# A change to a kernel

A Trainium2 kernel in raw Bass. Each change is traced through the code before it is run; then its result is given, and at the end why.

## The inputs

From the reference program:

~~~python
D_MODEL = 1024
BATCH = 1
SEQ = 1024
DEPTH = 1
EPS = 1e-6
POOL_WINDOWS = (2, 4, 8, 16)
POOL_GROUP = D_MODEL // 8
POOL_WIDTH = len(POOL_WINDOWS) * POOL_GROUP
DIL_PAIRS = ((128, 1), (512, 4), (2048, 16))
DIL_HEADS_PER_GROUP = 4
DIL_HEADS = len(DIL_PAIRS) * DIL_HEADS_PER_GROUP
DIL_HEAD_DIM = 64
DIL_QKV_WIDTH = DIL_HEADS * DIL_HEAD_DIM
DIL_OUT_WIDTH = DIL_HEADS_PER_GROUP * DIL_HEAD_DIM
REL_BUCKETS = 32
REL_MAX_DIST = 2048
SB_HEADS = 4
SB_HEAD_DIM = 128
SB_WIDTH = SB_HEADS * SB_HEAD_DIM
SB_BLOCK = 128
S5_WIDTH = D_MODEL // 2
S5_CH = 16
S5_GROUPS = S5_WIDTH // S5_CH
S5_STATE = 64
FFN_HIDDEN = ((8 * D_MODEL + 3 * 256 - 1) // (3 * 256)) * 256
N_BRANCHES = 4
IN_WIDTH = POOL_WIDTH + 3 * DIL_QKV_WIDTH + 3 * SB_WIDTH + S5_WIDTH
BRANCH_WIDTHS = (POOL_WIDTH, DIL_OUT_WIDTH, SB_WIDTH, S5_WIDTH)
BRANCH_WIDTH = sum(BRANCH_WIDTHS)
DN_HEAD_DIM = 128
DN_WIDTH = D_MODEL // 2
DN_HEADS = DN_WIDTH // DN_HEAD_DIM
SHORT_CONV = 4
GLA_VAL_DIM = 128
def setup_inputs(seed=0):
    out = dict(first_inputs(seed))
    for name, value in second_inputs(seed + 1).items():
        if name != "x":
            out[name + "_2"] = value
    return out
def setup_inputs(seed=0):
    import zlib
    import numpy as np
    out = dict(_drawn_inputs(seed))
    spreads = {}
    factors = {'pool_scale': 3.018,
     's5_a_re': 200.0,
     's5_a_im': 62.72,
     's5_log_dt': 64.0,
     's5_b_re': 64.0,
     's5_b_im': 64.0,
     's5_c_re': 64.0,
     's5_c_im': 64.0,
     'ffn_norm_g': 2.955}
    for name, (base, spread) in spreads.items():
        noise = np.random.default_rng([zlib.crc32(name.encode()), seed]).standard_normal(out[name].shape)
        drawn = base * np.exp(spread * noise) if base else spread * noise
        out[name] = jnp.asarray(drawn.astype(out[name].dtype))
    for name, factor in factors.items():
        out[name] = (out[name] * factor).astype(out[name].dtype)
    return out
~~~

## The kernel

This version passes the check below. Parts that the changes do not touch are left out, as marked.

~~~python
import math
import numpy as np
import concourse.bass as bass
from concourse import mybir
from concourse.alu_op_type import AluOpType as ALU
F32 = mybir.dt.float32
F32R = mybir.dt.float32r
I32 = mybir.dt.int32
ACT = mybir.ActivationFunctionType
AXX = mybir.AxisListType.X
T = 1024
NEG = -1.0e30
# ... lines 13 to 34 left out
def shape_constants():
# ... lines 36 to 48 left out
    c["scanm"] = np.broadcast_to((np.arange(T) % 64 != 0).astype(np.float32), (128, T))
    c["tpos"] = np.broadcast_to(np.arange(T, dtype=np.float32), (128, T))
# ... lines 51 to 82 left out
        for ft in fts:
            plan.append((name, ft, k0, kt))
    def merge(b, kt, beside=()):
        for ft in range(9):
# ... lines 87 to 133 left out
    return PLAN[i][0].endswith(("_s12", "_s34"))
def last_sums(i):
    for j in range(i + 1, min(i + 4, len(PLAN))):
        if PLAN[j][0].endswith("_s34"):
            return j
def used_part(i):
    if i + 2 < len(PLAN) and PLAN[i + 2][0].endswith("_s34"):
        return slice(4, 8)
    return slice(0, PLAN[i][3])
TB = 4 * T
# ... lines 144 to 161 stand in the diff
    "hidden": "f1_h f2_h",
    "silu": "f1_silu f2_silu f2_tap hn_m",
    "sums_pool": "w_sum t_sum sv_w sv_c22 t1_add",
    "seven_pe": "sv_1 sv_5 sv_7",
    "seven_act": "sv_p1 sv_p5 t_hi",
    "seven_dve": "sv_u2 sv_u3 sv_c11 sv_c21 sv_c12 t_lo",
    "dil_pe": "dil_s dil_t dil_o",
    "dil_act": "dil_q dil_k dil_v dil_e dil_p",
    "dil_dve": "dil_sb dil_m dil_oc dil_vt",
    "sb_pe": "sb_s sb_e sb_o",
# ... lines 172 to 186 left out
class Signals:
    def __init__(self, new):
        self.new, self.sems, self.now, self.value, self.written = new, {}, {}, {}, False
    def count(self, kind, which, by):
        name = SEMAPHORE.get(kind, kind)
        n = self.now[name] = self.now.get(name, 0) + by
# ... lines 193 to 200 left out
    def give(self, kind, *which):
        return self.count(kind, which, 1)
    def land(self, kind, *which):
        return self.count(kind, which, 16)
    def at(self, kind, which):
        return SEMAPHORE.get(kind, kind), self.value[kind, which] if self.written else 0
class Counted:
    def then_inc(self, *a):
        return self
    def activation(self, *a, **k):
        return self
# ... lines 212 to 217 left out
    def matmul(self, *a, **k):
        return self
# ... lines 220 to 223 left out
    def preload_act_table_set(self, *a, **k):
        return self
    def reciprocal(self, *a, **k):
        return self
    def scalar_tensor_tensor(self, *a, **k):
        return self
# ... lines 230 to 233 left out
    def tensor_scalar(self, *a, **k):
        return self
    def tensor_tensor(self, *a, **k):
        return self
# ... lines 238 to 241 left out
class Engine:
    def __init__(self, e, signals, own):
        self.e, self.signals, self.own, self.n, self.past, self.products = e, signals, own, 0, {}, 0
    def wait_ge(self, kind, *which):
        if (kind, which) == (self.own, (0,)):
            return
        name, value = self.signals.at(kind, which)
        if value > self.past.get(name, 0):
            self.e.wait_ge(self.signals.sems[name], value)
            self.past[name] = value
# ... lines 252 to 257 left out
    def next_product(self, name, ft, k0=0):
# ... lines 259 to 265 left out
    def take(self, pe, ring, name, *until):
        p = ring[0]
        ring.append(ring.pop(0))
        for x in self.read_by.get(p, ()):
            pe.wait_ge(*x)
        self.read_by[p] = until
        self.place[name] = p
        return self.aps[p]
    def of(self, name):
        return self.aps[self.place[name]]
def build(nc, A, out, scr, spill, bsc, hid):
    from contextlib import ExitStack
    ctx = ExitStack()
    with ctx:
        sig = Signals(lambda kind: ctx.enter_context(nc.semaphore(kind)))
        give, land = sig.give, sig.land
        named = [0]
        def mem(name, addr, shape, dt=F32):
            named[0] += 1
            h = nc.alloc_sbuf_tensor_at(f"{name}_{named[0]}", list(shape), dt, offset=addr)
            return h[tuple(slice(None) for _ in shape)]
        def tile(name, addr, dt=F32):
            return mem(name, addr, [128, T], dt)
        PS = ctx.enter_context(nc.psum_tensor("PS", [128, 8, 512], F32))
# ... lines 290 to 292 left out
        bank = Pairs(banks)
# ... lines 294 to 299 left out
        ones = mem("ones", base + 2752, [128, 128])
# ... lines 301 to 305 left out
        base0 = ring_at + 9 * TB
# ... lines 307 to 332 left out
        def weights_lo(dve, i):
            ks = used_part(i)
            dve.wait_ge("w_hi", i)
            dve.e.tensor_tensor(wlos[i % RING][:, ks, :], raws[i % RING][:, ks, :],
                                whis[i % RING][:, ks, :].bitcast(F32), ALU.subtract).then_inc(*give("w_lo", i))
        def begin_sp(sp, name, ft, k0=0):
# ... lines 339 to 342 left out
        def begin_act(act, name, ft, k0=0):
# ... lines 344 to 347 left out
        def begin_dve(dve, name, ft, k0=0):
# ... lines 349 to 353 left out
        half = [slice(0, 512), slice(512, 1024)]
# ... lines 355 to 357 left out
        def half_steps(pe, i, ps, xs, hf, order=None, done=True):
# ... lines 359 to 397 left out
        def inverse_root(act, dst, src, n, signal, tables=True):
            if tables:
                act.e.preload_act_table_set("natural_log_exp_and_others")
            act.wait_ge("c_eps")
            act.e.activation(dst, src, ACT.Ln, scale=1.0 / n, bias=epsc).then_inc(*give(signal[0] + "_ln", *signal[1:]))
            act.wait_ge(signal[0] + "_ln", *signal[1:])
            act.e.activation(dst, dst, ACT.Exp, scale=-0.5).then_inc(*give(*signal))
        def hi_of(act, dst, src, *signal):
            act.e.copy(dst, src).then_inc(*give(*signal))
        def lo_of(dve, dst, src, hi, *signal):
            dve.e.tensor_tensor(dst, src, hi.bitcast(F32), ALU.subtract).then_inc(*give(*signal))
# ... lines 409 to 416 left out
        X = mem("x", heap, [128, 8, T])
# ... lines 418 to 441 left out
        def input_pe(pe):
            total = psum.take(pe, [2], "x_ss", ("xn_rstd_ln", 1))
            pe.wait_ge("c_ones")
            for k in range(8):
                pe.wait_ge("x_sq", k, 0)
                pe.e.matmul(total[:, half[0]], ones, xtmp[k % 3][:, half[0]], start=(k == 0), stop=(k == 7)).then_inc(*give("x_ss", k, 0))
# ... lines 448 to 450 left out
            for k in range(8):
                next(steps[0])
                next(steps[1])
                if 3 <= k < 7:
                    pe.wait_ge("x_add", k - 3)
                    pe.e.matmul(total[:, half[1]], ones, squared[2 * k - 6], start=(k == 3), stop=(k == 6)).then_inc(*give("x_ss", k - 3, 1))
# ... lines 457 to 459 left out
            for g in range(2):
                pe.e.matmul(rows[0:4, 512 * g:512 * g + 384], relb[:, 4 * g:4 * g + 4], hot[:, 384 * g:384 * g + 384], start=True, stop=True).then_inc(*give("bias_mm", g))
            rows = psum.take(pe, [2], "bias2", ("bias_row", 2))
            pe.e.matmul(rows[0:4, 0:384], relb[:, 8:12], hot[:, 768:1152], start=True, stop=True).then_inc(*give("bias_mm", 2))
            drive([half_steps(pe, i, ps, XNH, 1) for i, ps in first])
        def input_act(act):
            act.e.preload_act_table_set("natural_log_exp_and_others")
            def square(k, hf):
                act.wait_ge(f"away{k}", "x", 1) if hf else act.wait_ge(f"lane{k}", "x")
                if k >= 3 and not hf:
                    act.wait_ge("x_ss", k - 3, 0)
                into = squared[k] if hf else xtmp[k % 3][:, half[0]]
                act.e.activation(into, X[:, k, half[hf]], ACT.Square).then_inc(*give("x_sq", k, hf))
            def root(hf):
                act.wait_ge("x_ss", 3 if hf else 7, hf)
# ... lines 475 to 494 left out
        def input_dve(dve):
            dve.e.memset(ones, 1.0).then_inc(*give("c_ones"))
# ... lines 497 to 503 left out
            for hf in range(2):
                dve.wait_ge("xn_rstd", hf)
                for k in range(8):
# ... lines 507 to 513 left out
                    if 2 <= k < 6 and not hf:
                        j = k - 2
                        dve.wait_ge("x_sq", 2 * j + 1, 1)
# ... lines 517 to 519 left out
            for g in range(3):
                dve.wait_ge("bias_mm", g)
# ... lines 522 to 677 left out
        for hf in range(2):
# ... lines 679 to 825 left out
        def s5_act(act):
# ... lines 827 to 845 left out
            for hf in range(2):
# ... lines 847 to 866 left out
                act.e.activation(work[0], work[3], ACT.Sin, scale=2 * math.pi).then_inc(*give("s5_sin", hf, 0))
                act.wait_ge("s5_turn", hf, 1)
                act.e.activation(work[1], work[4], ACT.Sin, scale=2 * math.pi).then_inc(*give("s5_sin", hf, 1))
# ... lines 870 to 895 left out
        def s5_dve(dve):
# ... lines 897 to 899 left out
            for hf in range(2):
# ... lines 901 to 913 left out
                dve.e.scalar_tensor_tensor(flat4(y), flat4(y), -1.0, flat4(cltmp), ALU.mult, ALU.subtract).then_inc(*give("s5_cl", hf))
            dve.wait_ge("s5_cl", 1)
            dve.wait_ge("bsc")
            for hf in range(2):
# ... lines 918 to 930 left out
                dve.e.tensor_tensor(wr, wr, wt, ALU.subtract).then_inc(*give("s5_w", hf, 0))
# ... lines 932 to 960 left out
                dve.e.tensor_tensor(Q, P, Q, ALU.subtract).then_inc(*give("s5_turn", hf, 0))
# ... lines 962 to 965 left out
                dve.e.tensor_tensor(R, P, R, ALU.subtract).then_inc(*give("s5_turn", hf, 1))
# ... lines 967 to 991 left out
                dve.e.tensor_tensor(H[0][:, :, 1:128], v8(P)[:, :, 0:127], v8(R)[:, :, 0:127], ALU.subtract).then_inc(*give("s5_h", hf, 0))
# ... lines 993 to 1019 left out
        def cond_sp(sp, j0):
            adr, _ = COND[j0]
            def load(i):
# ... lines 1023 to 1025 left out
                sp.e.dma_start(adr[i % 3], A["w_ada"][k, :, j * T:(j + 1) * T]).then_inc(*land(f"adr{i % 3}", j0, i))
# ... lines 1027 to 1035 left out
        def cond_dve(dve, j0):
            adr, ada = COND[j0]
            for i in range(16):
# ... lines 1039 to 1047 left out
                if k == 7:
# ... lines 1049 to 1051 left out
                    dve.wait_ge("ada_mm", j)
# ... lines 1053 to 1058 left out
        def cond_pe(pe, j0):
            _, ada = COND[j0]
            for i in range(16):
                yield
                j = j0 + i // 8
                if i % 8 == 7:
# ... lines 1065 to 1070 left out
                    ins.then_inc(*give("ada_mm", j))
# ... lines 1072 to 1172 left out
        def early_act(act, gates, into, clear, tables=None):
# ... lines 1174 to 1222 left out
        def pool_mix_pe(pe, g):
# ... lines 1224 to 1229 left out
            ins.then_inc(*give("pool_mm", g))
# ... lines 1231 to 1241 left out
        def pool_mix_act(act, g):
            src = window_tiles(g)[3]
            act.wait_ge("pool_mm", g)
            act.e.activation(src[:, PADW:], psum.of(f"pmix{g}"), ACT.Identity, scale=vec("pool_s", g)).then_inc(*give("pool_y", g))
            act.wait_ge("pool_y", g)
            hi_of(act, Y[0][:, g, :], src[:, PADW:], "yp_hi", g)
        def pool_dve(dve):
# ... lines 1249 to 1253 left out
            for g in range(4):
# ... lines 1255 to 1273 left out
                dve.e.tensor_tensor(dst[:, PADW:], dst[:, PADW:], u[:, PADW:], ALU.subtract).then_inc(*give("pool_m", g, 2))
# ... lines 1275 to 1464 left out
        def dil_dve(dve):
# ... lines 1466 to 1504 left out
            dve.wait_ge("ada_mm", 3)
# ... lines 1506 to 1577 left out
        def combine_dve(dve, beside):
# ... lines 1579 to 1587 left out
            for g in range(3):
                dve.e.tensor_tensor(dE[:, g, :, :], m[g], dM, ALU.subtract).then_inc(*give("comb_e", g))
# ... lines 1590 to 1713 left out
        def sb_act(act):
            def scores(u):
# ... lines 1716 to 1722 left out
                act.e.activation(t1[:, cs], t1[:, cs], ACT.Exp, scale=-1.0).then_inc(*act.step())
# ... lines 1724 to 1801 left out
        def sb_dve(dve):
# ... lines 1803 to 1807 left out
            def parts(u):
# ... lines 1809 to 1811 left out
                dve.e.tensor_tensor(lo[:, cs], t2[:, cs], hi[:, cs].bitcast(F32), ALU.subtract).then_inc(*give("sb_lo", n))
# ... lines 1813 to 1908 left out
        def out_act(act):
# ... lines 1910 to 1913 left out
            for ft in range(8):
# ... lines 1915 to 1918 left out
                act.e.activation(sq_tmp if ft else sq_acc, X2[:, ft, :], ACT.Square).then_inc(*give("sq", ft))
                act.e.activation(HN[ft][0], X2[:, ft, :], ACT.Identity, scale=vec("ffn_g", ft)).then_inc(*give("hn_hi", ft))
                if ft >= 2:
                    scaled_act(act, ft - 2)
        def scaled_act(act, ft):
            act.wait_ge("hn_lo", ft)
            act.wait_ge(f"away{ft}", "x1")
            act.e.activation(X2[:, ft, :], X2[:, ft, :], ACT.Identity, scale=vec("ffn_g", ft)).then_inc(*give("hn_m", ft))
        def out_dve(dve):
# ... lines 1928 to 1930 left out
            def add_square(ft):
                dve.wait_ge("sq", ft)
                dve.wait_ge("sq_add", ft - 1) if ft > 1 else dve.wait_ge("sq", 0)
                dve.e.tensor_tensor(sq_acc, sq_acc, sq_tmp, ALU.add).then_inc(*give("sq_add", ft))
            for ft in range(8):
# ... lines 1936 to 1943 left out
                dve.e.scalar_tensor_tensor(HN[ft][1], X2[:, ft, :], vec("ffn_g", ft), HN[ft][0].bitcast(F32), ALU.mult, ALU.subtract).then_inc(*give("hn_lo", ft))
            return lambda: add_square(7)
        FPAD = 2
        PARTS = [(c, sum(FFN_CUT[:c]), n) for c, n in enumerate(FFN_CUT)]
        LAST = len(PARTS) - 1
# ... lines 1949 to 1970 left out
        GUV = [tile("guv", tmp_at + 8320 + (2 + n) * TB) for n in range(2)]
# ... lines 1972 to 2057 left out
        def ffn_pool(pool, f):
# ... lines 2059 to 2067 left out
            pool.e.tensor_tensor(m["11"], m["12"], m["11"], ALU.subtract).then_inc(*give("t_sum", f, 1))
            blocks(4, 0)
            blocks(4, 1)
            pool.e.tensor_tensor(m["12"], m["22"], m["12"], ALU.subtract).then_inc(*give("t_sum", f, 3))
            pool.wait_ge("t_sum", f, 1)
            pool.e.tensor_tensor(m["22"], m["22"], m["11"], ALU.subtract).then_inc(*give("t_sum", f, 2))
            pool.wait_ge("t_sum", f, 2)
            pool.e.tensor_tensor(m["21"], m["21"], m["22"], ALU.subtract).then_inc(*give("t_sum", f, 4))
            plain = PLAIN[f - 1]
            for i in range(plain, 23):
                n = PAIR[f][min(i, 21)]
                a, b, s = (raws[(n + x) % RING] for x in range(3))
                if i < 22:
# ... lines 2081 to 2085 left out
                    pool.e.tensor_tensor(s[:, 4:8, :], s[:, 0:4, :], a[:, 0:4, :], ALU.subtract).then_inc(*give("w_sum", n + 2))
                if i > plain:
                    results_pool(pool, f, i - 1, FUV[(i - 1) % 2][:, half[1]] if f == 1 else GSG[1][:, FPAD + 512:])
                if i < 22:
                    pool.wait_ge("w_lo", n)
                    pool.e.tensor_tensor(a[:, 0:4, :], a[:, 0:4, :], b[:, 0:4, :], ALU.subtract).then_inc(*pool.step())
                    pool.wait_ge("w_sum", n + 2)
                    pool.e.tensor_tensor(a[:, 4:8, :], a[:, 4:8, :], s[:, 4:8, :], ALU.subtract).then_inc(*give("w_sum", n + 3))
# ... lines 2094 to 2101 left out
        def sum_lo(dve, f, j):
            dve.wait_ge("t_hi", f, j)
            dve.e.tensor_tensor(TF[j][1], SUMS[f][SUM_AT[j]], TF[j][0].bitcast(F32), ALU.subtract).then_inc(*give("t_lo", f, j))
# ... lines 2105 to 2216 left out
        def ffn1_act(act):
# ... lines 2218 to 2225 left out
            act.wait_ge("f1_ss")
# ... lines 2227 to 2248 left out
            for c, k0, n in PARTS:
                for ft in range(16 if c == LAST else 8):
# ... lines 2251 to 2254 left out
                    if c == LAST:
# ... lines 2256 to 2258 left out
                        act.wait_ge("f1_x", LAST, k, hf)
# ... lines 2260 to 2263 left out
                        act.e.activation((tail_tmp if k else tail_sq)[:, half[hf]], X2[:, k, half[hf]], ACT.Square).then_inc(*give("t1_sq", k, hf))
        def tail_pool(pool):
            for hf in range(2):
                t = tail_sq[:, half[hf]]
                for k in range(1, 8):
                    pool.wait_ge("t1_sq", k, hf)
                    pool.wait_ge("t1_add", k - 1, hf) if k > 1 else pool.wait_ge("t1_sq", 0, hf)
                    pool.e.tensor_tensor(t, t, tail_tmp[:, half[hf]], ALU.add).then_inc(*give("t1_add", k, hf))
        def ffn1_dve(dve, before_root):
# ... lines 2273 to 2312 left out
            for c, k0, n in PARTS[:LAST]:
# ... lines 2314 to 2322 left out
            c, k0, n = PARTS[LAST]
            for hf in range(2):
                x, t = X2[:, :, half[hf]], tail_sum[hf]
                for ft in range(8):
# ... lines 2327 to 2330 left out
                    dve.wait_ge("f1_x", LAST - 1, ft)
                    dve.e.tensor_tensor(x[:, ft, :], psum.of(j)[:, half[hf]], x[:, ft, :], ALU.add).then_inc(*give("f1_x", LAST, ft, hf))
                    dve.wait_ge("f1_x", LAST, ft, hf)
# ... lines 2334 to 2343 left out
        def ffn2_pe(pe):
# ... lines 2345 to 2356 left out
                product(pe, dense, "w_up2", 22 + i, WHOLE2, ("f2_raw", 1, i))
            as_banks()
            for i in range(PLAIN[1], 22):
                seven_pe(pe, 2, i)
            as_pairs()
            for c in range(LAST):
                down_pe(pe, 2, c)
            hs = hidden_of(2, LAST)
            for ft in range(8):
                down_half(pe, 2, ft, 0, hs)
# ... lines 2367 to 2372 stand in the diff
            drive([half_steps(pe, i, ps, [(hi, lo, (ready, ready)) for hi, lo, ready in hs], hf)])
        def tap(act, v, i):
            ft = 22 * v + i
            if i:
                act.wait_ge("f2_h", i - 1)
            act.e.activation(GCB[v], GSG[v][:, FPAD:], ACT.Identity, scale=vec("fconv", 88 + ft), bias=vec("fconv_b", ft)).then_inc(*give("f2_tap", v, i))
        def ffn2_act(act):
            _, _, ga, ba = COMB[1]
            def silu(i):
                act.wait_ge("f2_conv", 0, i)
# ... lines 2383 to 2386 left out
            for n, (i, v) in enumerate(plain):
# ... lines 2388 to 2399 left out
                if v == 0 and i >= 2:
                    hidden_hi(act, 2, i - 1, GUV[(i - 1) % 2])
# ... lines 2402 to 2406 left out
                if i == 1 and v:
                    hidden_hi(act, 2, i - 1, GUV[(i - 1) % 2])
            for i in range(PLAIN[1], 22):
# ... lines 2410 to 2419 left out
                hidden_hi(act, 2, i - 1, GUV[(i - 1) % 2])
# ... lines 2421 to 2423 left out
            for c, k0, n in PARTS:
                for ft in range(16 if c == LAST else 8):
                    begin_act(act, "w_down2", ft % 8, k0)
                    if c == 0:
                        if ft == 0:
                            act.wait_ge("sv_c12", 2, 21)
                            act.wait_ge("sv_c22", 2, 21)
                            tap(act, 0, 21)
                            tap(act, 1, 21)
                            silu(21)
                            hidden_hi(act, 2, 21, GUV[1])
                        act.wait_ge(f"away{ft}", "in", 2)
# ... lines 2436 to 2441 stand in the diff
                dve.wait_ge("f2_tap", v, i)
                dve.e.scalar_tensor_tensor(dst, raw[:, 1:T + 1], vec("fconv", 44 + ft), dst, ALU.mult, ALU.add).then_inc(*dve.step())
                dve.wait_ge(*dve.last)
                dve.e.scalar_tensor_tensor(dst, raw[:, 0:T], vec("fconv", ft), dst, ALU.mult, ALU.add).then_inc(*give("f2_conv", v, i))
            def times(i):
                if i >= 2:
                    dve.wait_ge("f2_lo", i - 2)
                dve.wait_ge("f2_conv", 1, i)
                dve.wait_ge("f2_silu", i)
                dve.e.tensor_tensor(GUV[i % 2], GCB[0], GCB[1], ALU.mult).then_inc(*give("f2_h", i))
# ... lines 2452 to 2456 left out
            for n, (i, v) in enumerate(plain):
# ... lines 2458 to 2467 left out
                if (i == 1 and v) or (i >= 2 and not v):
                    hidden_lo(dve, 2, i - 1, GUV[(i - 1) % 2])
            for i in range(PLAIN[1], 22):
# ... lines 2471 to 2479 left out
                hidden_lo(dve, 2, i - 1, GUV[(i - 1) % 2])
# ... lines 2481 to 2484 left out
            for c, k0, n in PARTS[:LAST]:
                for ft in range(8):
                    j = begin_dve(dve, "w_down2", ft, k0)
                    if c == 0 and ft == 0:
                        conv(0, 21)
                        conv(1, 21)
                        times(21)
                        hidden_lo(dve, 2, 21, GUV[1])
                    dve.wait_ge("prod", j)
                    dve.wait_ge("f2_x", c - 1, ft) if c else dve.wait_ge("res", ft)
                    dve.e.scalar_tensor_tensor(X1[:, ft, :], psum.of(j), gt_f(ft), X1[:, ft, :], ALU.mult, ALU.add).then_inc(*give("f2_x", c, ft))
            c, k0, n = PARTS[LAST]
            for hf in range(2):
                x, t = X1[:, :, half[hf]], GUV[0][:, half[hf]]
                for ft in range(8):
# ... lines 2500 to 2509 stand in the diff
                        else:
                            dve.wait_ge("t2_sum", ft - 1, hf)
                            dve.e.tensor_tensor(t, t, x[:, ft, :], ALU.add).then_inc(*give("t2_sum", ft, hf))
        X1 = X2
        sh_a, sc_a, gt_a, sh_f, sc_f, gt_f = (lambda k, o=o, n=1: mod[:, o + k:o + k + n] for o in (0, 8, 16, 24, 32, 40))
        COMB = [[comb[:, 32 * n + 8 * j:32 * n + 8 * j + 8] for j in range(4)] for n in range(2)]
        HX1 = [(XH[0][:, k, :], XH[1][:, k, :], (("ln0_lo", k, 0), ("ln0_lo", k, 1))) for k in range(8)]
        HX = [(hi, lo, ready[1]) for hi, lo, ready in HX1]
        HX2 = [(XH[0][:, k, :], XH[1][:, k, :], (("ln1_lo", k, 0), ("ln1_lo", k, 1))) for k in range(8)]
        WHOLE2 = [(hi, lo, ready[1]) for hi, lo, ready in HX2]
        sm = tile("sm", y_at)
        ltmp = [None] + [[tile("ltmp", at + n * TB) for n in range(4)] for at in (y_at + 6 * TB, base0)]
        lmu = [None] + [tile("lmu", at) for at in (y_at + 4 * TB, base0 + 4 * TB)]
        lrstd = [None] + [tile("lrstd", at) for at in (y_at + 5 * TB, base0 + 5 * TB)]
# ... lines 2524 to 2534 left out
        def ln_sum_pe(pe, ln, hf, total, ready):
            ps = bank.take(pe, [6], f"{ln}_s{hf}", (f"{ln}_mu", hf))
            pe.wait_ge(*ready, hf)
            pe.e.matmul(ps, ones, total[:, half[hf]], start=True, stop=True).then_inc(*give(f"{ln}_s", hf))
        def ln_square_pe(pe, ln, k, hf):
            if k == 0:
                bank.take(pe, [7], f"{ln}_ss{hf}", (f"{ln}_root_ln", hf))
            pe.wait_ge(f"{ln}_sq", k, hf)
            pe.e.matmul(bank.of(f"{ln}_ss{hf}"), ones, ltmp[int(ln[2])][k % 4][:, half[hf]], start=(k == 0), stop=(k == 7)).then_inc(*give(f"{ln}_ss", k, hf))
        def ln_square_act(act, ln, k, hf, X):
            act.wait_ge(f"{ln}_c", k, hf)
            if k >= 4:
                act.wait_ge(f"{ln}_ss", k - 4, hf)
            act.e.activation(ltmp[int(ln[2])][k % 4][:, half[hf]], X[:, k, half[hf]], ACT.Square).then_inc(*give(f"{ln}_sq", k, hf))
        def ln_root_act(act, ln, hf, dst):
            act.e.preload_act_table_set("natural_log_exp_and_others")
            act.wait_ge(f"{ln}_ss", 7, hf)
            inverse_root(act, dst[:, half[hf]], bank.of(f"{ln}_ss{hf}"), T, (f"{ln}_root", hf), tables=False)
        def ln_mu_dve(dve, ln, hf, mu):
            dve.wait_ge(f"{ln}_s", hf)
            dve.e.tensor_scalar(mu[:, half[hf]], bank.of(f"{ln}_s{hf}"), 1.0 / T, None, ALU.mult).then_inc(*give(f"{ln}_mu", hf))
            dve.wait_ge(f"{ln}_mu", hf)
        def ln_centre_dve(dve, ln, k, hf, mu, X, *ready):
            dve.wait_ge(*ready, k, hf)
            x = X[:, k, half[hf]]
            dve.e.tensor_tensor(x, x, mu[:, half[hf]], ALU.subtract).then_inc(*give(f"{ln}_c", k, hf))
# ... lines 2561 to 2566 left out
        def modulated(k, hf):
            return X1[:, k, half[0]] if hf == 0 else MB[:, k, :]
        def ln_last_act(act, ln, k, hf, X):
            x = X[:, k, half[hf]]
            act.wait_ge(f"{ln}_x", k, hf)
            if ln == "ln2":
                act.e.activation(x, x, ACT.Identity, scale=vec("ln2_g", k), bias=vec("ln2_b", k)).then_inc(*give("xo", k, hf))
# ... lines 2574 to 2577 left out
            act.e.activation(modulated(k, hf), x, ACT.Identity, scale=gs[:, k:k + 1], bias=bs[:, k:k + 1]).then_inc(*give(f"{ln}_m", k, hf))
# ... lines 2579 to 2583 left out
        def ln_first_pe(pe, ln, slot, total, ready):
            if slot == 0:
                ln_sum_pe(pe, ln, 0, total, ready)
            elif slot in (1, 2):
                for k in range(4 * slot - 4, 4 * slot):
                    ln_square_pe(pe, ln, k, 0)
        def ln_first_act(act, ln, slot, rstd, X):
            if slot in (1, 2):
                for k in range(4 * slot - 4, 4 * slot):
                    ln_square_act(act, ln, k, 0, X)
            elif slot == 3:
                ln_root_act(act, ln, 0, rstd)
            for k in SCALED.get(slot - 1, ()):
                ln_last_act(act, ln, k, 0, X)
        def ln_first_dve(dve, ln, slot, mu, rstd, X, *ready):
            if slot == 1:
                ln_mu_dve(dve, ln, 0, mu)
            if slot in (1, 2):
                for k in range(4 * slot - 4, 4 * slot):
                    ln_centre_dve(dve, ln, k, 0, mu, X, *ready)
            for k in SCALED.get(slot, ()):
                ln_scale_dve(dve, ln, k, 0, rstd, X)
            if ln == "ln1":
                for k in SCALED.get(slot - 2, ()):
                    ln_lo_dve(dve, ln, k, 0)
        L0 = [between[2:9], [mem("l0", y_at + TB + n * TB // 2, [128, 512]) for n in range(7)]]
        def ln0_sum_pe(pe, hf):
            ps = bank.take(pe, [7], f"ln0_s{hf}", ("ln0_mu", hf))
            pe.wait_ge("t1_sum", 7, hf)
            pe.e.matmul(ps, ones, tail_sum[hf], start=True, stop=True).then_inc(*give("ln0_s", hf))
        def ln0_rfin_pe(pe, hf):
            ps = bank.take(pe, [6], f"rfin{hf}", ("rfin_ln", hf))
            pe.wait_ge("t1_add", 7, hf)
            pe.e.matmul(ps, ones, tail_sq[:, half[hf]], start=True, stop=True).then_inc(*give("rfin_ss", hf))
        def ln0_square_pe(pe, k, hf):
            if k == 0:
                bank.take(pe, [7], f"ln0_ss{hf}", ("ln0_w", hf))
            pe.wait_ge("ln0_sq", k, hf)
            pe.e.matmul(bank.of(f"ln0_ss{hf}"), ones, L0[hf][k % 4], start=(k == 0), stop=(k == 7)).then_inc(*give("ln0_ss", k, hf))
        def ln0_rfin_act(act, hf):
            act.e.preload_act_table_set("natural_log_exp_and_others")
            act.wait_ge("rfin_ss", hf)
            inverse_root(act, L0[hf][6], bank.of(f"rfin{hf}"), T, ("rfin", hf), tables=False)
        def ln0_square_act(act, k, hf):
            act.wait_ge("ln0_c", k, hf)
            if k >= 4:
                act.wait_ge("ln0_ss", k - 4, hf)
            act.e.activation(L0[hf][k % 4], X2[:, k, half[hf]], ACT.Square).then_inc(*give("ln0_sq", k, hf))
        def ln0_root_act(act, hf):
            act.e.preload_act_table_set("natural_log_exp_and_others")
            act.wait_ge("ln0_w", hf)
            inverse_root(act, L0[hf][5], L0[hf][5], T, ("ln0_root", hf), tables=False)
        def ln0_last_act(act, k, hf):
# ... lines 2637 to 2642 left out
            act.e.activation(t, X2[:, k, half[hf]], ACT.Identity, scale=gs[:, k:k + 1], bias=bs[:, k:k + 1]).then_inc(*give("ln0_m", k, hf))
            act.wait_ge("ln0_m", k, hf)
            hi_of(act, XH[0][:, k, half[hf]], t, "ln0_hi", k, hf)
        def ln0_mu_dve(dve, hf):
            dve.wait_ge("ln0_s", hf)
            dve.e.tensor_scalar(L0[hf][4], bank.of(f"ln0_s{hf}"), 1.0 / T, None, ALU.mult).then_inc(*give("ln0_mu", hf))
            dve.wait_ge("ln0_mu", hf)
        def ln0_centre_dve(dve, k, hf):
            dve.wait_ge("f1_x", LAST, k, hf)
            x = X2[:, k, half[hf]]
            dve.e.scalar_tensor_tensor(x, x, vec("fin_g", k), L0[hf][4], ALU.mult, ALU.subtract).then_inc(*give("ln0_c", k, hf))
        def ln0_var_dve(dve, hf):
            m, w, rf = L0[hf][4:7]
            dve.wait_ge("rfin", hf)
            dve.wait_ge("ln0_c", 7, hf)
            dve.e.tensor_tensor(m, rf, rf, ALU.mult).then_inc(*dve.step())
            dve.wait_ge(*dve.last)
            dve.wait_ge("ln0_ss", 7, hf)
            dve.e.tensor_tensor(w, bank.of(f"ln0_ss{hf}"), m, ALU.mult).then_inc(*give("ln0_w", hf))
# ... lines 2662 to 2666 left out
        def ln0_scale_dve(dve, k, hf):
            x = X2[:, k, half[hf]]
            dve.wait_ge("ln0_sq", k, hf)
# ... lines 2670 to 2757 left out
        for kind, ft in PROJ:
# ... lines 2759 to 2795 left out
        def gla_steps(eng, gla, slot, skip=()):
# ... lines 2797 to 2804 left out
        def gla_pe(pe, hp, step):
# ... lines 2806 to 2858 left out
            elif step == "root":
                for hh, ring in enumerate(([3], dense)):
                    f = 4 + 2 * hp + hh
                    ps = psum.take(pe, ring, f"gn{f}", ("gn_root_ln", f, 0))
                    pe.wait_ge("gn_sq", f, 0)
                    sum_over_partitions(pe, ps, GR[hp][hh], True, True, "gn_ss", f, 0)
        def gla_act(act, hp, step):
            b, tA, tB = gb_[hp], gA[hp], gB[hp]
            if step == "gate":
# ... lines 2868 to 2875 left out
                act.e.activation(tB, tB, ACT.Exp, scale=-1.0).then_inc(*act.step())
                act.wait_ge(*act.last)
                act.e.activation(tB, tB, ACT.Ln, bias=1.0).then_inc(*give("gl_l", hp))
            elif step == "exp":
# ... lines 2880 to 2884 left out
                act.e.activation(b, b, ACT.Exp, scale=-1.0).then_inc(*give("gl_e", hp, 2))
# ... lines 2886 to 2897 left out
            elif step == "sq":
                for hh in range(2):
                    act.wait_ge("gl_oc", hp, hh)
                    act.e.activation(GR[hp][hh], GO[hp][hh], ACT.Square).then_inc(*give("gn_sq", 4 + 2 * hp + hh, 0))
            elif step == "root":
                act.e.preload_act_table_set("natural_log_exp_and_others")
                for hh in range(2):
                    f = 4 + 2 * hp + hh
                    act.wait_ge("gn_ss", f, 0)
# ... lines 2907 to 2912 left out
        def gla_dve(dve, hp, step):
# ... lines 2914 to 2930 left out
            if step == "sum":
# ... lines 2932 to 2934 left out
                dve.e.scalar_tensor_tensor(tA, tA, 0.0, tB, ALU.min, ALU.subtract).then_inc(*dve.step())
# ... lines 2936 to 2944 left out
                dve.e.tensor_tensor(tB.rearrange("p (c t) -> p c t", t=64), bl.unsqueeze(2).to_broadcast([128, 16, 64]), b3,
                                    ALU.subtract).then_inc(*give("gl_d", hp))
# ... lines 2947 to 3039 left out
        def proj_pe(pe):
# ... lines 3041 to 3051 left out
            def decays():
# ... lines 3053 to 3055 left out
                pe.e.matmul(ps[:, 0:32], upper, fl(la), start=True, stop=True).then_inc(*give("G_mm", 0))
                ps = psum.take(pe, dense, "gl", ("gl",), ("kl_sum",))
                pe.e.matmul(ps[:, 0:32], ones, fl(la), start=True, stop=True).then_inc(*give("G_mm", 1))
            def unit(ft):
                ps = psum.take(pe, dense, f"u{ft}", ("unit_root_ln", ft))
                pe.wait_ge("unit_sq", ft)
                sum_over_partitions(pe, ps, work_tile("sq", ft), True, True, "unit_ss", ft)
# ... lines 3063 to 3103 left out
        def proj_act(act):
            later = []
            puts = iter(range(8))
            def put():
                _, _, ga, ba = COMB[0]
                k = next(puts, None)
                if k is not None:
                    act.wait_ge("ln0_lo", k, 1)
                    act.e.activation(X2[:, k, :], X2[:, k, :], ACT.Identity, scale=ga[:, k:k + 1], bias=ba[:, k:k + 1]).then_inc(*give("put", k))
# ... lines 3113 to 3119 left out
            def gates():
# ... lines 3121 to 3127 left out
                act.e.activation(t1_, t1_, ACT.Exp, scale=-1.0).then_inc(*act.step())
# ... lines 3129 to 3131 left out
            def decays():
                act.e.preload_act_table_set("natural_log_exp_and_others")
                act.wait_ge("G_mm", 1)
# ... lines 3135 to 3146 left out
            def unit(ft):
                work_free(act, "sq", ft)
                act.wait_ge("conv_silu", ft)
                act.e.activation(work_tile("sq", ft), proj_dst(ft), ACT.Square).then_inc(*give("unit_sq", ft))
                def rest():
                    act.e.preload_act_table_set("natural_log_exp_and_others")
                    act.wait_ge("unit_ss", ft)
                    inverse_root(act, work_tile("sq", ft), psum.of(f"u{ft}"), 1, ("unit_root", ft), tables=False)
# ... lines 3155 to 3193 left out
        def proj_dve(dve):
# ... lines 3195 to 3214 left out
            def decays():
                dve.wait_ge("G_mm", 0)
# ... lines 3217 to 3220 left out
                dve.e.tensor_tensor(fl(kl), psum.of("gl")[:, 0:32], fl(G), ALU.subtract).then_inc(*give("kl_sum"))
# ... lines 3222 to 3238 left out
            def unit(ft):
                dve.wait_ge("unit_root", ft)
                dst = proj_dst(ft)
                dve.e.scalar_tensor_tensor(dst, dst, 128.0 ** -0.5 if ft < 4 else 1.0, work_tile("sq", ft), ALU.mult, ALU.mult).then_inc(*give("unit", ft))
# ... lines 3243 to 3365 left out
        def prep_dve(dve, b, wb, before):
# ... lines 3367 to 3412 left out
            for l in range(1, 7):
# ... lines 3414 to 3419 left out
                dve.e.tensor_tensor(Zb, Zb, bank.of(f"b2{b}{l}"), ALU.subtract).then_inc(*give("pp_z", b, l))
# ... lines 3421 to 3447 left out
        def norm_pe(pe, ring, f, hf):
            ps = bank.take(pe, ring, f"gn{f}{hf}", ("gn_root_ln", f, hf))
            pe.wait_ge("gn_sq", f, hf)
            pe.e.matmul(ps, ones, nrm[f][hf], start=True, stop=True).then_inc(*give("gn_ss", f, hf))
        def squares(act, f, hf):
            act.wait_ge("od", 4 * hf + 3, f)
            act.wait_ge("rd", 3, f) if hf == 0 else act.wait_ge("rc_o", 7, f)
            act.e.activation(nrm[f][hf], od_half(f, hf), ACT.Square).then_inc(*give("gn_sq", f, hf))
        def root(act, f, hf):
            act.wait_ge("gn_ss", f, hf)
# ... lines 3458 to 3467 left out
        def normed(dve, f, hf):
            dve.wait_ge("gn_z", f, hf)
            dve.wait_ge("gn_root", f, hf)
            dve.wait_ge("gn_sq", f, hf)
# ... lines 3472 to 3547 left out
                            dve.e.tensor_copy(Sn, p3).then_inc(*give("S", 1, h))
# ... lines 3549 to 3551 left out
                            dve.e.scalar_tensor_tensor(Sn, St_[h][c % 2], gl[:, c, h:h + 1], p3, ALU.mult, ALU.add).then_inc(*give("S", c + 1, h))
# ... lines 3553 to 3562 left out
        def delta_pe(pe):
# ... lines 3564 to 3566 left out
            def rest(s):
# ... lines 3568 to 3597 left out
        def delta_act(act):
            act.e.preload_act_table_set("natural_log_exp_and_others")
            def rest(s):
# ... lines 3601 to 3628 left out
        def delta_dve(dve):
            def rest(s):
# ... lines 3631 to 3651 left out
            delta_steps([chained(lanes[n], then[n]) for n in range(4)], chunk_dve(dve), rest)
# ... lines 3653 to 3672 left out
        def o_sp(sp):
            for k in range(8):
# ... lines 3675 to 3679 left out
                sp.e.dma_start(X1[:, k, :], spill[:, k, :]).then_inc(*land(f"lane{k}", "back"))
            for ft in range(16):
                begin_sp(sp, "w_o", ft % 8)
                for k in SCALED.get(ft - 8, ()):
# ... lines 3684 to 3700 left out
        def o_act(act):
            for ft in range(3, 16):
                begin_act(act, "w_o", ft % 8)
                if ft >= 8:
                    ln_first_act(act, "ln1", ft - 8, lrstd[1], X1)
        def o_tile(dve, i, ft, hf):
            x, t = X1[:, :, half[hf]], sum1[:, half[hf]]
# ... lines 3708 to 3716 left out
        def o_dve(dve):
            for ft in range(3, 16):
                i = begin_dve(dve, "w_o", ft % 8)
                if ft >= 8:
                    ln_first_dve(dve, "ln1", ft - 8, lmu[1], lrstd[1], X1, "x1")
# ... lines 3722 to 3724 left out
        def ln1_second_pe(pe):
            yield
            ln_sum_pe(pe, "ln1", 1, sum1, ("sum1", 7))
            for _ in range(4):
                yield
            for k in range(8):
                ln_square_pe(pe, "ln1", k, 1)
                if k % 2:
                    yield
        def ln1_second_act(act):
            for k in range(8):
                ln_square_act(act, "ln1", k, 1, X1)
            ln_root_act(act, "ln1", 1, lrstd[1])
            for k in range(8):
                ln_last_act(act, "ln1", k, 1, X1)
        def ln1_second_dve(dve):
            ln_mu_dve(dve, "ln1", 1, lmu[1])
            for k in range(8):
                ln_centre_dve(dve, "ln1", k, 1, lmu[1], X1, "x1")
            for k in range(9):
                if k < 8:
# ... lines 3746 to 3766 stand in the diff
                for k in range(8):
                    sp.wait_ge("xo", k, hf)
                    sp.e.dma_start(out[:, k, half[hf]], X1[:, k, half[hf]]).then_inc(*land(f"lane{k}", "out", hf))
            for k in range(8):
                sp.wait_ge(f"lane{k}", "out", 1)
        def tensor(pe):
            input_pe(pe)
            s5_pe(pe)
            merge_pe(pe, 3, YS5, beside=cond_pe(pe, 0))
            pool_pe(pe)
# ... lines 3777 to 3852 left out
        bank.read_by, bank.place = {}, {}
# ... lines 3854 to 3860 left out
def layouts(i):
# ... lines 3862 to 3866 left out
    def cols(v):
        v = v.reshape(-1, 128)
        return v.T
    d = {"xT": f(a["x"][0].T.reshape(8, 128, T).transpose(1, 0, 2))}
# ... lines 3871 to 3922 left out
~~~

## The check

Each version is built for the chip and then run in the instruction-level simulator with its race detector on. The run must end, and the outputs must be finite and agree with the reference within bounds. A version can fail by a data race, a semaphore race, a deadlock, NaN or inf, wrong values, a read of memory that it has not written, or a refusal by the build. The simulator fills memory that was never written with NaN and refuses most reads of bytes that still belong to an earlier tile. The race detector takes semaphore waits and drains, with what follows from them, as order. Queue order serves between TensorE's matmuls and transposes, except in the row-tile case below; on another engine it does not order a compute instruction's write after an earlier compute instruction's read, whatever the distance. It also counts as data races, when nothing orders them, two engines on one PSUM bank and 32-partition quadrant, reads included; two matmuls from different row tiles of one tiling mode into one bank and quadrant; and two Pool instructions in which different Q7 cores both read or both write the same 16 partitions, the cores being counted from each operand's start partition. A wait on an engine's compute instruction covers its earlier compute instructions. Most reads of SBUF or PSUM bytes last written under another tensor's name are refused, padding included.

## Change 1, to the kernel above

~~~diff
--- before.py
+++ after.py
@@ -144,18 +144,18 @@
 SHARED = {
     "parts_hi": "xn_hi gx_hi ys5_hi yp_hi yd_hi ysb_hi mx_hi hn_hi f1_hi ln0_hi ox_hi ln1_hi f2_hi",
     "parts_lo": "xn_lo gx_lo ys5_lo yp_lo yd_lo ysb_lo mx_lo hn_lo f1_lo ln0_lo ox_lo ln1_lo f2_lo",
-    "pe_sums": "x_ss f1_ss rfin_ss ln0_s ln0_ss ln1_s ln1_ss ln2_s ln2_ss gn_ss unit_ss ada_mm bias_mm pool_mm G_mm",
+    "pe_sums": "x_ss f1_ss rfin_ss ln0_s ln0_ss ln1_s ln1_ss ln2_s ln2_ss ln2_total gn_ss unit_ss ada_mm bias_mm pool_mm G_mm",
     "pe_turned": "s5_ut s5_wt s5_yt yd_t dil_vT sb_vT abt_t tok kt_t gl_kT",
     "act_roots": "xn_rstd_ln xn_rstd f1_root_ln f1_root rfin_ln rfin ln0_root_ln ln0_root ln1_root_ln ln1_root ln2_root_ln ln2_root "
                  "gn_root_ln gn_root unit_root_ln unit_root",
-    "act_squares": "x_sq sq t1_sq ln0_sq ln1_sq ln2_sq gn_sq unit_sq",
+    "act_squares": "x_sq sq t1_sq ln0_sq ln1_sq ln2_sq ln2_mu_sq gn_sq unit_sq",
     "act_gates": "beta na la_soft gl kl eG_exp",
     "dve_gates": "abt la_raw la G kl_sum eG cmb",
     "s5_act": "s5_ua s5_ug s5_wT s5_ks s5_sin s5_yc s5_u",
     "s5_dve": "s5_w s5_cl s5_turn s5_rot s5_h s5_hz s5_yu",
     "s5_pe": "s5_kmm s5_bu s5_y",
     "ln_x": "ln0_x ln1_x ln2_x",
-    "ln_dve": "ln0_c ln1_c ln2_c ln0_mu ln1_mu ln2_mu ln0_w",
+    "ln_dve": "ln0_c ln1_c ln2_c ln0_mu ln1_mu ln2_mu ln2_rest ln2_sum ln2_d ln2_var ln0_w",
     "ln_m": "ln0_m ln1_m",
     "sums_x": "x2 f1_x x1 f2_x",
     "sums_dve": "x_add sq_add t1_sum sum1 t2_sum",
@@ -2367,6 +2367,8 @@
             for ft in range(8):
                 down_half(pe, 2, ft, 1, hs)
                 ln_first_pe(pe, "ln2", ft, GUV[0], ("t2_sum", 7))
+                if ft == SHIFT:
+                    ln_sum_pe(pe, "ln2", 1, GUV[0], ("t2_sum", SHIFT - 1))
         def down_half(pe, f, ft, hf, hs):
             c, k0, n = PARTS[LAST]
             i, ps = opened(pe, dense, DOWN[f], ft, (f"f{f}_x", LAST, ft, hf), k0=k0)
@@ -2436,6 +2438,8 @@
                         act.e.activation(X1[:, ft, :], X1[:, ft, :], ACT.Identity, scale=ga[:, ft:ft + 1], bias=ba[:, ft:ft + 1]).then_inc(*give("res", ft))
                     if ft >= 8:
                         ln_first_act(act, "ln2", ft - 8, lrstd[2], X1)
+                        for k in SHIFTED.get(ft - 8, ()):
+                            ln2_square_act(act, k)
         def ffn2_dve(dve):
             def conv(v, i):
                 ft, raw, dst = 22 * v + i, GSG[v], GCB[v]
@@ -2500,10 +2504,11 @@
                     j = begin_dve(dve, "w_down2", ft, k0)
                     if hf:
                         ln_first_dve(dve, "ln2", ft, lmu[2], lrstd[2], X1, "f2_x", LAST)
+                        ln2_shift_dve(dve, ft)
                     dve.wait_ge("prod", j)
                     dve.wait_ge("f2_x", LAST - 1, ft)
                     dve.e.scalar_tensor_tensor(x[:, ft, :], psum.of(j)[:, half[hf]], gt_f(ft), x[:, ft, :], ALU.mult, ALU.add).then_inc(*give("f2_x", LAST, ft, hf))
-                    if ft:
+                    if ft and not (hf and ft >= SHIFT):
                         dve.wait_ge("f2_x", LAST, ft, hf)
                         if ft == 1:
                             dve.e.tensor_tensor(t, x[:, 0, :], x[:, 1, :], ALU.add).then_inc(*give("t2_sum", 1, hf))
@@ -3746,21 +3751,69 @@
                     ln_scale_dve(dve, "ln1", k, 1, lrstd[1], X1)
                 if k:
                     ln_lo_dve(dve, "ln1", k - 1, 1)
+        SHIFT = 4
+        SHIFTED = {5: range(0, 5), 6: range(5, 6), 7: range(6, 7)}
+        var = lrstd[2][:, half[1]]
+        mu_sq = mem("musq", base0 + 6 * TB, [128, 512])
+        def ln2_square(k):
+            return ltmp[2][k % 4][:, half[1 - k // 4]]
+        def ln2_square_act(act, k):
+            act.wait_ge("ln2_c", k, 1)
+            act.e.activation(ln2_square(k), X1[:, k, half[1]], ACT.Square).then_inc(*give("ln2_sq", k, 1))
+        def ln2_shift_dve(dve, slot):
+            total, rest = ln2_square(0), GUV[0][:, half[1]]
+            if slot == SHIFT + 1:
+                dve.wait_ge("ln2_s", 1)
+                dve.e.tensor_scalar(lmu[2][:, half[1]], bank.of("ln2_s1"), 1.0 / (128 * SHIFT), None, ALU.mult).then_inc(*give("ln2_mu", 1))
+                dve.wait_ge("ln2_mu", 1)
+            for k in SHIFTED.get(slot, ()):
+                ln_centre_dve(dve, "ln2", k, 1, lmu[2], X1, "f2_x", LAST)
+            for k in {6: range(1, 5), 7: range(5, 7)}.get(slot, ()):
+                dve.wait_ge("ln2_sq", k, 1)
+                dve.wait_ge("ln2_sum", k - 1) if k > 1 else dve.wait_ge("ln2_sq", 0, 1)
+                dve.e.tensor_tensor(total, total, ln2_square(k), ALU.add).then_inc(*give("ln2_sum", k))
+            if slot == 7:
+                for k in (5, 6):
+                    dve.wait_ge("ln2_c", k, 1)
+                    dve.wait_ge("ln2_rest", k - 1) if k > 5 else dve.wait_ge("ln2_c", 4, 1)
+                    dve.e.tensor_tensor(rest, rest if k > 5 else X1[:, 4, half[1]], X1[:, k, half[1]], ALU.add).then_inc(*give("ln2_rest", k))
         def ln2_pe(pe):
-            ln_sum_pe(pe, "ln2", 1, GUV[0], ("t2_sum", 7))
-            for k in range(8):
-                ln_square_pe(pe, "ln2", k, 1)
+            total, rest = ln2_square(0), GUV[0][:, half[1]]
+            s = bank.take(pe, [6], "ln2_s2", ("ln2_d",))
+            pe.wait_ge("ln2_rest", 6)
+            pe.e.matmul(s, ones, rest, start=True, stop=False).then_inc(*give("ln2_total", 0))
+            pe.wait_ge("ln2_c", 7, 1)
+            pe.e.matmul(s, ones, X1[:, 7, half[1]], start=False, stop=True).then_inc(*give("ln2_s", 2))
+            ss = bank.take(pe, [7], "ln2_ss1", ("ln2_var",))
+            pe.wait_ge("ln2_sum", 6)
+            pe.e.matmul(ss, ones, total, start=True, stop=False).then_inc(*give("ln2_total", 1))
+            pe.wait_ge("ln2_sq", 7, 1)
+            pe.e.matmul(ss, ones, ln2_square(7), start=False, stop=True).then_inc(*give("ln2_ss", 7, 1))
         def ln2_act(act):
-            for k in range(8):
-                ln_square_act(act, "ln2", k, 1, X1)
-            ln_root_act(act, "ln2", 1, lrstd[2])
+            ln2_square_act(act, 7)
+            act.wait_ge("ln2_d")
+            act.e.activation(mu_sq, lmu[2][:, half[0]], ACT.Square).then_inc(*give("ln2_mu_sq"))
+            act.e.preload_act_table_set("natural_log_exp_and_others")
+            act.wait_ge("ln2_var")
+            inverse_root(act, var, var, 1, ("ln2_root", 1), tables=False)
             for k in range(8):
                 ln_last_act(act, "ln2", k, 1, X1)
         def ln2_dve(dve):
-            ln_mu_dve(dve, "ln2", 1, lmu[2])
+            d = lmu[2][:, half[0]]
+            ln_centre_dve(dve, "ln2", 7, 1, lmu[2], X1, "f2_x", LAST)
+            dve.wait_ge("ln2_s", 2)
+            dve.e.tensor_scalar(d, bank.of("ln2_s2"), 1.0 / T, None, ALU.mult).then_inc(*give("ln2_d"))
+            dve.wait_ge("ln2_d")
             for k in range(8):
-                ln_centre_dve(dve, "ln2", k, 1, lmu[2], X1, "f2_x", LAST)
+                if k == 6:
+                    dve.wait_ge("ln2_mu_sq")
+                    dve.wait_ge("ln2_ss", 7, 1)
+                    dve.e.scalar_tensor_tensor(var, bank.of("ln2_ss1"), 1.0 / T, mu_sq, ALU.mult, ALU.subtract).then_inc(*give("ln2_var"))
+                x = X1[:, k, half[1]]
+                dve.wait_ge("ln2_sq", k, 1)
+                dve.e.tensor_tensor(x, x, d, ALU.subtract).then_inc(*give("ln2_d", k))
             for k in range(8):
+                dve.wait_ge("ln2_d", k)
                 ln_scale_dve(dve, "ln2", k, 1, lrstd[2], X1)
         def ln2_sp(sp):
             for hf in range(2):
~~~

### Trace

1. Hunks in order.
 - SHARED: `ln2_total` joins `pe_sums`, `ln2_mu_sq` joins `act_squares`, and `ln2_rest ln2_sum ln2_d ln2_var` join `ln_dve`.
 - ffn2_pe: in the second half at `ft == SHIFT` (4), a sum of GUV[0] half 1 goes into bank 6.
 - ffn2_act: squares for SHIFTED slots 5, 6, 7 go into ltmp[2].
 - ffn2_dve: `ln2_shift_dve` is added, and t2_sum is skipped for hf 1, ft >= 4.
 - The tail adds SHIFT, SHIFTED, `var` (lrstd[2] half 1), `mu_sq` (base0+6*TB, 2 KiB) and `ln2_square`, and rewrites ln2_pe, ln2_act and ln2_dve.

2. Semaphores. Does any merged semaphore get increments from two engines? All `ln2_total` gives are on PE, `ln2_mu_sq` is on ACT, and the four new kinds in `ln_dve` are on DVE. The key is `(kind, which)`, so `give("ln2_d")` with () and `give("ln2_d", k)` with (k,) are distinct values. `ln2_s` has keys 0, 1, 2. Each waited key has a give: ln2_mu 1, ln2_rest 6, ln2_sum 6, ln2_var, and ln2_root_ln 1 through inverse_root. ("t2_sum", 7, 1) is no longer given; its printed waiter was the old ln2_pe, now removed. Slot 0 waits on ("t2_sum", 7, 0), which is still given.

3. Slot 4, PE. `ln_sum_pe(pe, "ln2", 1, GUV[0], ("t2_sum", 3))` waits for t2_sum 3,1. DVE gives that in hf 1, ft 3, needing only product 3, which PE has already issued. Bank 6 was held by ln2_s0, and take waits ("ln2_mu", 0), a slot 1 event on DVE. No cycle. The total covers tiles 0 to 3.

4. Slot 5, DVE. It waits ln2_s 1, writes lmu[2] half 1 with scale 1/512, the mean of 4*128 values, then waits ln2_mu 1. It centres k = 0..4. Tile 4 has f2_x LAST,4,1 from slot 4, before this call. Is the in-place write of x[3] ordered after the t2_sum read of it on the same engine? PE waited t2_sum 3,1 before ln2_s 1, and DVE waited ln2_s 1, so yes. Tile 4 was read by no t2_sum.

5. ACT squares. `ltmp[2][k % 4][:, half[1 - k // 4]]`: k 0..3 use half 1 of tiles 0..3, and k 4..7 use half 0 of tiles 0..3. Eight distinct places. Half 0 held the first-half squares read by PE. Does ACT overwrite at k = 4 before PE finished? `ln2_square_act` waits only ln2_c. However ACT slot 3 ran ln_root_act with `act.wait_ge("ln2_ss", 7, 0)`, which covers every such read. Closed.

6. Half 1 of ltmp[2] and lmu[2] is now written in slot 5, while second-half products run; formerly it came after them. The tiles that lived at base0 before are in omitted lines. Half 0 of the same tiles is already overwritten from slot 1. That does not itself prove half 1 dead, since the products of this half read columns of half 1. The printed addresses place GUV above tmp_at and give no hidden tile at base0. This stays a residual risk, not a finding.

7. Slot cycle between ACT and DVE. ACT slot 5: begin_act, ln_first_act, then waits ln2_c 0..4 from DVE slot 5. DVE slot 5 needs w_hi from begin_act, issued earlier. DVE slot 6 waits ln2_sq 1..4, given in ACT slot 5, and centres 5. ACT slot 6 squares 5. DVE slot 7 centres 6, then waits ln2_sq 5 and 6; ACT slot 7 gives 6 after ln2_c 6, already issued. ACT's ln_last calls in slot 7 wait ln2_x from DVE slot 6. No cycle shows.

8. Square sum. k = 1 waits ln2_sq 1 and ln2_sq 0; k > 1 waits its square and ln2_sum k-1. The accumulator is square(0), written by ACT once and after that only by DVE. k runs 1..4 in slot 6 and 5, 6 in slot 7. All seven squares are in.

9. `rest`. At k = 5, GUV[0] half 1 = x4 + x5, with waits on ln2_c 5 and ln2_c 4. PE's earlier read of these bytes is covered by DVE's wait on ln2_s 1. At k = 6 x6 is added, with waits on ln2_c 6 and ln2_rest 5. Tile name and writer are the same.

10. Skipped t2_sum. For ft 4..7 the stt still gives f2_x; later readers wait on f2_x through ln_centre_dve. Nothing else used the removed wait.

11. ln2_pe. Bank 6 take waits ln2_mu 1. The first matmul (start) takes rest, the second takes X1[:, 7] after ln2_c 7 (not start). The PSUM page of the Trainium skill says a start clears the bits of its whole bank and quadrants. No other matmul comes between in bank 6, and the next pair uses bank 7, whose prior reader ln2_root_ln 0 is waited. DVE reads bank 6 after ln2_s 2 while PE works in bank 7, so the banks differ. ACT reads no PSUM here.

12. Arithmetic. Tiles 0..3 shifted sum to zero, so tiles 4..7 give the full shifted sum; d = sum/1024. Variance = ss/1024 - d*d, then inverse_root with n = 1 gives Ln(var + eps), as the former scale 1/T did. The final x is shifted x minus d. The shift is near the mean, so cancellation is small.

13. `d = lmu[2][:, half[0]]` overwrites the first-half mean. DVE centres of half 0 read it earlier; is that ordered? ACT squares (k, 0) waited ln2_c (k, 0), PE used them for ln2_ss, and DVE later waited ln2_sq (k, 1), after them on ACT. Closed.

14. Subtract loop. x[k] -= d follows ln2_sq k,1 for the ACT read. The rest reads of x4..x6 and PE's read of x7 are covered by ln2_s 2, because PE waited ln2_rest 6. At k = 6 it waits ln2_mu_sq and ln2_ss 7,1: ACT gives mu_sq after ln2_d, and PE's ss needs ln2_sq 7, given before. No cycle. The stt has one PSUM input and one SBUF input, legal for VectorE.

15. `var` is written by DVE, then ACT waits ln2_var for Ln in place, and Exp follows its own wait. Scaling waits ln2_d k; the wait on the root inside ln_scale_dve is in an omitted line of unchanged code.

16. `mu_sq` at base0+6*TB is a new address just past lrstd[2]. It is written by ACT after ln2_d, hence after ln2_s 2, which covers all PE products. It is read only after ln2_mu_sq. Its other neighbours in SBUF are not printed; X1 overlapping there cannot be shown. All names (SHIFT, SHIFTED, var) are bound in build before the engine programs are traced.

17. Weighing. Orders, values and counts close. The riskiest new access is the slot 5 square into ltmp[2], closed for its half 0 by the ACT wait on ln2_ss 7,0. The open part is the prior tenant of half 1 and of base0+6*TB, where a data race would be the likely form. A pass is forecast.

Verdict before the run: it passes the check (chance of passing: 77 in 100).

### Result

The version passed the check. It also gave the right result on a Trainium2 chip.

## Why change 1 passed

A near version failed with a data race:

~~~text
PsumBankConflict: PSUM bank conflict (core 0): Activation READ(PS) and the earlier DVE READ(PS) both use PSUM bank 6, partitions 0-31, and nothing orders them: the earlier instruction is DVE instruction #2386 and engine Activation is only synchronized with DVE instructions through #2385.
[cut]
~~~

From that version to this one:

~~~diff
--- before.py
+++ after.py
@@ -3792,6 +3792,6 @@
         def ln2_act(act):
             ln2_square_act(act, 7)
-            act.wait_ge("ln2_s", 2)
-            act.e.activation(mu_sq, bank.of("ln2_s2"), ACT.Square, scale=1.0 / T).then_inc(*give("ln2_mu_sq"))
+            act.wait_ge("ln2_d")
+            act.e.activation(mu_sq, lmu[2][:, half[0]], ACT.Square).then_inc(*give("ln2_mu_sq"))
             act.e.preload_act_table_set("natural_log_exp_and_others")
             act.wait_ge("ln2_var")
~~~

The easiest break is PSUM bank 6 in the tail. PE puts the shifted sum there as `ln2_s2`, and both DVE (for `d`) and ACT (for `mu_sq`) need that sum.

In this version only DVE reads the bank: `dve.e.tensor_scalar(d, bank.of("ln2_s2"), 1.0 / T, ...)`. ACT runs `act.wait_ge("ln2_d")` and squares the SBUF copy `lmu[2][:, half[0]]`. That wait also orders the copy's write before its read.

The near version had ACT wait for `("ln2_s", 2)` and square `bank.of("ln2_s2")` directly. DVE starts from the same signal, so nothing ordered the two reads. The message names an Activation read and DVE read #2386 in bank 6, with order only through #2385. The DVE read is likely the `tensor_scalar` that gives `ln2_d`.

The deciding rule is in the message, the check's text and the Trainium skill's PSUM page: two engines on one bank and quadrant conflict even when both read. That page reports `PSUM_COLLISION` and mostly wrong data on trn2. The near version on a chip: not run.

Bank 7 is ordered as well: ACT reads `var`, an SBUF tile, only after `ln2_var`.

The trace in hindsight. The forecast was right. Steps 11 and 14 decided it: ACT reads no PSUM in the tail, and `mu_sq` follows `ln2_d`. The trace did not ask what an ACT read of bank 6 would have met, which is where the near version broke.



Steps 6 and 16 rested on left-out lines for the earlier tenants of the upper halves and of `base0 + 6 * TB`; the pass shows no race or stale read there in the simulator. Step 15 left the root wait inside `ln_scale_dve` to unprinted code. Step 12's "The shift is near the mean" is a guess about the data. The shift identity is exact apart from rounding, and the values agreed in the simulator and on the chip.

To carry over. When a change lets two engines use one matmul result in PSUM, check that something orders their accesses to that bank and quadrant, even if both only read; a shared wait on the matmul does not. Here the second engine waits for the first one's SBUF copy and reads that instead.
